# A change to a kernel

A Trainium2 kernel in Tile. Each change is traced through the code before it is run; then its result is given, and at the end why.

## The inputs

From the reference program:

~~~python
D_MODEL = 1024
BATCH = 1
SEQ = 256
DEPTH = 2
N_A = (DEPTH + 1) // 2
N_B = DEPTH // 2
HEAD_DIM = 64
A_GROUPS = 3
A_HEADS_PER_GROUP = 5
A_HEADS = A_GROUPS * A_HEADS_PER_GROUP
A_WIDTH = A_HEADS * HEAD_DIM
DILATED_PATTERNS = ((128, 1), (512, 4), (2048, 16))
QUERY_BLOCK = 128
ROT_DIM = HEAD_DIM // 4
ROPE_THETA = 500000.0
NEG_INF = -1e30
CHUNK = 128
GMLP_HALF = 2 * D_MODEL
GMLP_GROUPS = 8
N_EXPERT_GROUPS = 4
EXPERTS_PER_GROUP = 4
N_EXPERTS = N_EXPERT_GROUPS * EXPERTS_PER_GROUP
TOP_K_INNER = 2
D_EXPERT = 256
EPS = 1e-6
kernel_name = "hybrid_dilated_attn_gmlp_hmoe_encoder"
_drawn_inputs = setup_inputs
def setup_inputs(seed: int = 0) -> dict:
    key = jax.random.key(seed)
    ks = jax.random.split(key, 24)
    f32 = jnp.float32
    def nrm(k, shape, fan_in, s=1.0):
        return jax.random.normal(k, shape, f32) * (s * fan_in ** -0.5)
    def gain(k, shape):
        return 1.0 + 0.02 * jax.random.normal(k, shape, f32)
    D = D_MODEL
    return {
        "x": jax.random.normal(ks[0], (BATCH, SEQ, D), f32),
        "c": jax.random.normal(ks[1], (BATCH, D), f32),
        "norm_mix": gain(ks[2], (DEPTH, D)),
        "norm_ffn": gain(ks[3], (DEPTH, D)),
        "w_ada": nrm(ks[4], (DEPTH, D, 6 * D), D, 0.5),
        "b_ada": 0.01 * jax.random.normal(ks[5], (DEPTH, 6 * D), f32),
        "a_w_qkv": nrm(ks[6], (N_A, D, 3 * A_WIDTH), D),
        "a_w_o": nrm(ks[7], (N_A, A_WIDTH, D), A_WIDTH),
        "b_w_in": nrm(ks[8], (N_B, D, 2 * GMLP_HALF), D),
        "b_v_gain": gain(ks[9], (N_B, GMLP_HALF)),
        "b_w_s": nrm(ks[10], (N_B, GMLP_GROUPS, CHUNK, CHUNK), CHUNK),
        "b_b_s": 1.0 + 0.01 * jax.random.normal(ks[11], (N_B, GMLP_GROUPS, CHUNK), f32),
        "b_w_o": nrm(ks[12], (N_B, GMLP_HALF, D), GMLP_HALF),
        "r_w_group": nrm(ks[13], (DEPTH, D, N_EXPERT_GROUPS), D),
        "r_b_group": 0.01 * jax.random.normal(ks[14], (DEPTH, N_EXPERT_GROUPS), f32),
        "r_w_expert": nrm(ks[15], (DEPTH, N_EXPERT_GROUPS, D, EXPERTS_PER_GROUP), D),
        "r_b_expert": 0.01 * jax.random.normal(ks[16], (DEPTH, N_EXPERT_GROUPS, EXPERTS_PER_GROUP), f32),
        "e_w_gate": nrm(ks[17], (DEPTH, N_EXPERTS, D, D_EXPERT), D),
        "e_w_up": nrm(ks[18], (DEPTH, N_EXPERTS, D, D_EXPERT), D),
        "e_w_down": nrm(ks[19], (DEPTH, N_EXPERTS, D_EXPERT, D), D_EXPERT),
        "final_norm": gain(ks[20], (D,)),
    }
def setup_inputs(seed=0):
    import zlib
    import numpy as np
    out = dict(_drawn_inputs(seed))
    spreads = {}
    factors = {'norm_mix': 4.728,
     'norm_ffn': 3.771,
     'b_ada': 2.864,
     'b_v_gain': 8.0,
     'b_b_s': 8.0,
     'r_b_group': 5.013,
     'r_b_expert': 8.0,
     'final_norm': 2.951}
    for name, (base, spread) in spreads.items():
        noise = np.random.default_rng([zlib.crc32(name.encode()), seed]).standard_normal(out[name].shape)
        drawn = base * np.exp(spread * noise) if base else spread * noise
        out[name] = __import__('jax').numpy.asarray(drawn.astype(out[name].dtype))
    for name, factor in factors.items():
        out[name] = (out[name] * factor).astype(out[name].dtype)
    return out
~~~

## The kernel

This version passes the check below. Parts that the changes do not touch are left out, as marked.

~~~python
from contextlib import ExitStack
import concourse.bass as bass
import concourse.tile as tile
from concourse import mybir
from concourse._compat import with_exitstack
F32 = mybir.dt.float32
F32R = mybir.dt.float32r
BF16 = mybir.dt.bfloat16
I32 = mybir.dt.int32
U32 = mybir.dt.uint32
AF = mybir.ActivationFunctionType
OP = mybir.AluOpType
AX = mybir.AxisListType
PSUM = bass.MemoryType.PSUM
P = 128
D = 1024
T = 256
DC = D // P
NB = T // P
NH = 15
HD = 64
NE = 16
CAP = 32
SL = 2 * CAP
NEG = -1e30
EPS = 1e-6
W8, W4, K1 = 18, 8, 8
W2 = 8
F_Y = (3, 1)
RG = 1
I_LN = 1
W3 = 2
QA = 1
A_B = ((4, 0, 0, 0), (0, 0, 0, 0))
A_C = (1, 4, 6)
A_G = (1, 2, 1, 1, 1)
A_J = (1, 2, 3, 4, 5, 6, 7)
A_V, A_S, A_O = (3, 4, 6, 7), (0, 1, 1, 1, 1, 1, 1, 1, 1, 0, 0, 1, 1), (0, 0, 0, 1, 1, 0, 0, 0)
A_L = (0, 1, 0, 0, 0, 0, 0, 0)
A_E = ((2, 1, 1, 0, 0, 0, 0, 0), (0, 0, 0, 0, 0, 0, 0, 0))
ON_PE = (tuple(range(12, 20)), tuple(range(0, 4)))
C_ID, C_IOTA, C_I16, C_G16, C_COS, C_SIN, C_FOLD, C_N = 0, 128, 160, 176, 192, 208, 224, 256
K_B, K_NORM, K_VG, K_C, K_S, K_N = 0, 96, 128, 144, 152, 160
@with_exitstack
def encoder(ctx: ExitStack, tc: tile.TileContext, a: dict, out: bass.AP, dbg=None):
    nc = tc.nc
    ctx.enter_context(tc.manual_schedule())
    const = ctx.enter_context(tc.tile_pool(name="const", bufs=1))
    w8 = ctx.enter_context(tc.tile_pool(name="w8", bufs=W8))
    w4 = ctx.enter_context(tc.tile_pool(name="w4", bufs=W4))
    k1 = ctx.enter_context(tc.tile_pool(name="k1", bufs=K1))
    sm = ctx.enter_context(tc.tile_pool(name="sm", bufs=3))
    ps = ctx.enter_context(tc.tile_pool(name="ps", bufs=1, space=PSUM))
    def big(name, shape=(P, 2048), dt=F32):
        return w8.tile(list(shape), dt, name=name, tag="w8")
    def mid(name, shape=(P, D), dt=F32):
        return w4.tile(list(shape), dt, name=name, tag="w4")
    def small(name, shape=(P, T), dt=F32):
        return k1.tile(list(shape), dt, name=name, tag="k1")
    def warm(n):
        p = bank("warm")
        for _ in range(n):
            mm(p, zeros.to_broadcast([P, P]), zeros.to_broadcast([P, 512]), start=True, stop=True)
    def load(name, src, shape=(P, 2048)):
        t = big(name, shape)
        nc.sync.dma_start(t, src)
        return t
    def bank(name, shape=(P, 512)):
        return ps.tile(list(shape), F32, name=name, tag="b", bufs=4)
    def bank2(name, shape=(P, 1024)):
        return ps.tile(list(shape), F32, name=name, tag="s", bufs=2)
    mm = nc.tensor.matmul
    V, S, G = nc.vector, nc.scalar, nc.gpsimd
    def rows(src, n):
        return bass.AP(tensor=src.tensor, offset=src.offset, ap=[[0, P], [1, n]])
    X = [const.tile([P, D], F32, name=f"X{b}") for b in range(NB)]
    cact = const.tile([P, D], F32, name="cact")
    cz = const.tile([P, DC, 37], F32, name="cz")
    G.memset(cz, 0.0)
    cst = const.tile([P, C_N], F32, name="cst")
    cols = const.tile([P, K_N], F32, name="cols")
    nc.sync.dma_start(cols, a["cols"])
    nc.sync.dma_start(cst, a["cst"][:, 0:C_N])
    trif = small("trif", (P, P))
# ... lines 85 to 87 left out
    rb = const.tile([P, 48], F32, name="rb")
    ident = cst[:, C_ID:C_ID + P]
    iota = cst[:, C_IOTA:C_IOTA + CAP]
    junk = const.tile([P, 512], BF16, name="junk")
    nhalf = const.tile([P, 1], F32, name="nhalf")
    G.memset(nhalf, -0.5)
    tri = const.tile([P, P], BF16, name="tri")
    G.tensor_copy(tri, trif)
    ones = const.tile([P, 1], BF16, name="ones")
    G.memset(ones, 1.0)
    zeros = const.tile([P, 1], BF16, name="zeros")
    G.memset(zeros, 0.0)
    sg = [const.tile([P, NB, 2, SL], F32, name=f"sg{i}") for i in range(2)]
    for t in sg:
        G.memset(t, 0.0)
    sx = const.tile([P, NB, 2, SL], F32R, name="sx")
    G.memset(sx.bitcast(F32), 0.0)
    modc = [const.tile([P, 48], F32, name=f"modc{l}") for l in range(2)]
    GS = {}
# ... lines 107 to 109 left out
    def ada_cols(l, i):
        if i < 8 and l:
            return (2 * i, 2 * i + 1)
        if i < 8:
            return (i, 8 + i)
        if i < 12:
            return (16 + 2 * (i - 8), 17 + 2 * (i - 8))
        if i < 20:
            return (24 + i - 12, 32 + i - 12)
        return (40 + 2 * (i - 20), 41 + 2 * (i - 20))
    def gains(l, f, j0, j1):
        if (l, f) not in GS:
            GS[l, f] = (const.tile([P, DC], F32, name=f"G{l}{f}"), const.tile([P, DC], F32, name=f"B{l}{f}"))
        g, b = GS[l, f]
        sh, sc = (24, 32) if f else (0, 8)
        kb = K_B + 48 * l
        kn = K_NORM + 16 * l + 8 * f
        for j in [slice(j0, j1)]:
            o = lambda base: slice(base + j0, base + j1)
            V.tensor_tensor(g[:, j], modc[l][:, o(sc)], cols[:, o(kb + sc)], op=OP.add)
            V.scalar_tensor_tensor(g[:, j], g[:, j], 1.0, cols[:, o(kn)], op0=OP.add, op1=OP.mult)
            V.tensor_tensor(b[:, j], modc[l][:, o(sh)], cols[:, o(kb + sh)], op=OP.add)
    def row_gate(l, f):
        ada_upto(24 * l + (24 if f else 12))
        c0 = 40 if f else 16
        col = sm.tile([P, DC], F32, name="gcol")
        V.tensor_tensor(col, modc[l][:, c0:c0 + 8], cols[:, K_B + 48 * l + c0:K_B + 48 * l + c0 + 8], op=OP.add)
        g = mid("gt")
        row_of(g, col)
        gt[l, f] = g
    def row_of(out, col):
        for h in range(2):
            p = bank("pgt", (P, 4, P))
            for j in range(4):
                nc.tensor.transpose(p[:, j, :], col[:, 4 * h + j:4 * h + j + 1].to_broadcast([P, P]), ident)
            S.activation(out[:, h * 512:(h + 1) * 512], p.rearrange("p a b -> p (a b)"), AF.Copy)
    ada_wait = []
    def ada_load(n):
        for _ in range(n):
            l, i = divmod(ada_next[0], 24)
            ada_next[0] += 1
            ada_wait.append((l, i, load("wada", a["w_ada"][l, i])))
    def ada(n, ahead=0):
        for _ in range(n):
            if not ada_wait:
                ada_load(1)
            l, i, w = ada_wait.pop(0)
            if i in ON_PE[l]:
                ada_mm(l, i, w)
            else:
                ada_tile(l, i, w)
                if i == 19 or (l, i) == (1, 7):
                    gains(l, int(i == 19), 0, 8)
        ahead = min(ahead, 24 - ada_next[0] + len(ada_wait))
        if ahead > len(ada_wait):
            ada_load(ahead - len(ada_wait))
    acc, rows_done = {}, []
    def ada_mm(l, i, w):
# ... lines 168 to 179 left out
    def ada_close():
        while rows_done:
            l, r0, n, t = rows_done.pop(0)
            p = bank("pcol", (P, 4, n))
            for q in range(4):
                mm(p[:, q, :], t[:, q * P:(q + 1) * P], cst[:, C_FOLD:C_FOLD + n], start=True, stop=True)
            V.tensor_copy(modc[l][:, 4 * r0:4 * (r0 + n)].rearrange("p (r q) -> p q r", q=4), p)
            if l == 0:
                gains(l, 1, 0, 8)
    def ada_tile(l, i, w):
        for h, c in enumerate(ada_cols(l, i)):
            V.scalar_tensor_tensor(w[:, h * D:(h + 1) * D], w[:, h * D:(h + 1) * D], 1.0, cact, op0=OP.mult, op1=OP.mult,
                                   accum_out=modc[l][:, c:c + 1])
    def ada_upto(n):
        while ada_next[0] - len(ada_wait) < n:
            ada(1)
        ada_close()
    def square(src, n, ss):
        S.activation(junk, src[:, n * 512:(n + 1) * 512], AF.Square, scale=1.0 / 32.0,
                     accum_out=ss[:, n:n + 1])
    def rstd(ss):
        V.scalar_tensor_tensor(ss[:, 2:3], ss[:, 0:1], EPS, ss[:, 1:2], op0=OP.add, op1=OP.add)
        r = sm.tile([P, 1], F32, name="rstd")
        G.tensor_tensor(r, ss[:, 2:3], nhalf, op=OP.pow)
        return r
    def sums():
        return [sm.tile([P, 3], F32, name="ss") for b in range(NB)]
    def turn_x(xT, b, h, eng):
        p = bank("ptr", (P, 4, P))
        for j in range(4):
            nc.tensor.transpose(p[:, j, :], X[b][:, (4 * h + j) * P:(4 * h + j + 1) * P], ident)
        o = xT[:, 4 * h:4 * h + 4, b * P:(b + 1) * P]
        if eng is S:
            S.activation(o, p, AF.Copy)
        else:
            eng.tensor_copy(o, p)
    def turn_all(squares=True):
        xT = big("xT", (P, DC, T))
        for h in range(2):
            for b in range(NB):
                turn_x(xT, b, h, V if h == squares else S)
                if squares and h == 0:
                    square(X[b], 1, fin[b])
        return xT, [rstd(fin[b]) for b in range(NB)]
    def row_scale(rs):
        p = bank("prs", (P, T))
        for b in range(NB):
            nc.tensor.transpose(p[:, b * P:(b + 1) * P], rs[b].to_broadcast([P, P]), ident)
        r = small("rsr")
        V.tensor_copy(r, p)
        return r
    def natural(x):
        return x.rearrange("p (m r) -> p r m", r=2)
    def parity(x):
        return x.rearrange("p (r m) -> p r m", r=2)
    def modulate(l, j, xT, rsr, hx, w, n, done=None):
        g, bb = GS[l, 0]
        t = small("hj")
        if l:
            V.scalar_tensor_tensor(t, xT[:, j, :], g[:, j:j + 1], rsr, op0=OP.mult, op1=OP.mult)
        else:
            V.scalar_tensor_tensor(parity(t), natural(xT[:, j, :]), g[:, j:j + 1], natural(rsr), op0=OP.mult,
                                   op1=OP.mult)
        fresh = not done
        if fresh:
            done = mid("whi", dt=F32R), mid("wlo", dt=F32R)
# ... lines 246 to 252 left out
    def split(w, n, m=P):
        hi, lo = mid("whi", dt=F32R), mid("wlo", dt=F32R)
        S.activation(hi[:m, :n], w, AF.Copy)
        V.tensor_tensor(lo[:m, :n], w, hi[:m, :n].bitcast(F32), op=OP.subtract)
        return hi, lo
    def residual(y, g, b, n):
        sl = slice(n * 512, (n + 1) * 512)
        t = mid("rt", (P, 512))
        V.tensor_tensor(t, y[:, sl], g[:, sl], op=OP.mult)
        V.tensor_tensor(X[b][:, sl], X[b][:, sl], t, op=OP.add)
        if (b, n) == (0, 0):
            fin[:] = sums()
        if n == 0:
            square(X[b], n, fin[b])
    RT = {}
    def router_load(l):
        RT[l] = small("wr", (P, DC, 32))
        nc.sync.dma_start(RT[l], a["w_r"][l])
    def router_prep(l):
        ada_upto(24 * l + 20)
        g, bb = GS[l, 1]
        wr = RT[l]
        wg = const.tile([P, DC, 32], F32, name="wg", tag="wg", bufs=1)
        V.tensor_tensor(wg, wr, g[:, :, None].to_broadcast([P, DC, 32]), op=OP.mult)
        p = bank("plb", (P, 24))
        for k in range(DC):
            mm(p, bb[:, k:k + 1].to_broadcast([P, P]), wr[:, k, 0:24], start=(k == 0), stop=(k == 7))
        lb = sm.tile([P, 24], F32, name="lb", bufs=1)
        V.tensor_tensor(lb, p, rb[:, 24 * l:24 * l + 24], op=OP.add)
        RT[l] = (wg, lb)
    def three(x, w):
        return ((x[0], w[0]), (x[1], w[0]), (x[0], w[1]))
    WTS = {}
    def weights(l, p, part):
        w = WTS.setdefault((l, p), {})
        if part not in w and p < 8:
            w[part] = True
            if part < 2:
                for e in range(2):
                    w[e, part] = load("wgu", a["e_gu"][l, 2 * p + e, part])
            else:
                for e in range(2):
                    w[2, e] = load("wdn", a["e_dn"][l, 2 * p + e], (P, 2, D))
    def attention():
        csil = sm.tile([P, DC], F32, name="csil", bufs=1)
# ... lines 298 to 316 left out
        def acc(b, n):
            return pq[b, n][:, :480] if n < 2 else pk[b][:, (n - 2) * 512:(n - 2) * 512 + 480]
        def project(o, j, w):
            for b in range(NB):
                for i, (x_, w_) in enumerate(three(hx, w)):
                    for n in range(2):
                        mm(o(b, n), x_[:, j, b * P:(b + 1) * P], w_[:, n * 480:(n + 1) * 480],
                           start=(j == 0 and i == 0), stop=(j == 7 and i == 2))
        for j in range(DC):
# ... lines 326 to 333 left out
            for u in range(2):
                project(lambda b, n: acc(b, 2 * u + n), j, ws[u])
        ada_next[0] = DC
        wv = {0: load("wv", a["w_v"][0], (P, 2, 960))}
        vs = {0: split(wv[0][:, 0, :], 960)}
        QK = [big("QK", (P, 30, HD)) for b in range(NB)]
# ... lines 340 to 348 left out
        VV = big("VV", (P, NB, 960))
        QT = [big("QT", (P, 8, T)) for _ in range(2)]
        def rope(b):
            r1, r2 = QK[b][:, :, 0:8], QK[b][:, :, 8:16]
            cos = cst[:, None, C_COS + 8 * b:C_COS + 8 * b + 8].to_broadcast([P, 30, 8])
            sin = cst[:, None, C_SIN + 8 * b:C_SIN + 8 * b + 8].to_broadcast([P, 30, 8])
            t = mid("rope", (P, 4, 30, 8))
            V.tensor_tensor(t[:, 0], r1, cos, op=OP.mult)
            V.tensor_tensor(t[:, 1], r2, sin, op=OP.mult)
            V.tensor_tensor(t[:, 2], r2, cos, op=OP.mult)
            V.tensor_tensor(t[:, 3], r1, sin, op=OP.mult)
            V.tensor_tensor(r1, t[:, 0], t[:, 1], op=OP.subtract)
            V.tensor_tensor(r2, t[:, 2], t[:, 3], op=OP.add)
        def turn_qk(b, u):
            p = bank2("pT", (P, 8, P))
            for c in range(8):
                w = P if c < 7 else HD
                src = QK[b].rearrange("p h d -> p (h d)")[:, u * 960 + c * P:u * 960 + c * P + w]
                nc.tensor.transpose(p[:w, c, :], src, ident)
            sl = slice(b * P, (b + 1) * P)
            S.activation(QT[u][:, 0:7, sl], p[:, 0:7, :], AF.Copy)
            V.tensor_copy(QT[u][:HD, 7, sl], p[:HD, 7, :])
        pav, PT, prob, tot = {}, {}, {}, {}
        mask = []
        def score(s):
            h, qb = divmod(s, 2)
            p = bank2("pS")
            own = slice(qb * P, (qb + 1) * P)
            for g, (c0, keys) in enumerate(((128, slice(0, T)), (512, own), (384, own))):
                i = 3 * h + g
                r = slice((i % 2) * HD, (i % 2) * HD + HD)
                mm(p[:, c0:c0 + keys.stop - keys.start], QT[0][r, i // 2, own], QT[1][r, i // 2, keys],
                   start=True, stop=True)
            return p
        def soften(s, p):
            e = mid("prob", (P, 512))
            mn = sm.tile([P, 1], F32, name="mn")
            V.tensor_tensor_reduce(e, p[:, 128:640], mask[0][:, s % 2, :], -0.125, -NEG, OP.add, OP.min, mn)
            tot[s] = sm.tile([P, 1], F32, name="tot")
            S.activation(e, e, AF.Exp, bias=mn, scale=-1.0, accum_out=tot[s])
            prob[s] = e
        def normalise(s):
            ri = sm.tile([P, 1], F32, name="ri")
            V.reciprocal(ri, tot.pop(s))
            V.tensor_scalar_mul(prob[s], prob[s], ri)
        def turn(s):
            h, qb = divmod(s, 2)
            if qb == 0:
                PT[h] = PT[h - 1] if h % 2 else big("PT", (P, 2, 4, T))
            e = prob.pop(s)
            p = bank("pP", (P, 4, P))
            for c in range(4):
                nc.tensor.transpose(p[:, c, :], e[:, c * P:(c + 1) * P], ident)
            S.activation(PT[h][:, h % 2, :, qb * P:(qb + 1) * P], p, AF.Copy)
# ... lines 403 to 418 left out
                if i % 2 == 1 or i == NH - 1:
                    w = P if i % 2 else HD
                    S.activation(natural(ox[0][:w, c, :]), parity(pav[c][:w, :]), AF.Copy)
                    V.tensor_tensor(natural(ox[1][:w, c, :]), parity(pav[c][:w, :]),
                                    natural(ox[0][:w, c, :].bitcast(F32)), op=OP.subtract)
        for j in range(DC):
            if j + 1 < DC:
                if (j + 1) % 2 == 0:
                    wv[j + 1] = load("wv", a["w_v"][(j + 1) // 2], (P, 2, 960))
                if j == 5:
                    mask.append(load("mask", a["mask"], (P, NB, 512)))
                vs[j + 1] = split(wv[(j + 1) // 2 * 2][:, (j + 1) % 2, :], 960)
            else:
                soften(0, score(0))
            project(lambda b, n: pv[b, n][:, :480], j, vs.pop(j))
            if j < 2:
                rope(j)
            elif 3 <= j < 7:
                turn_qk((j - 3) % 2, (j - 3) // 2)
            if j in A_V:
                ada(1)
            if j == 7:
                ada(0, 3)
        router_load(0)
        nc.sync.dma_start(rb, rows(a["rb"], 48))
        for b in range(NB):
            for n in range(2):
                o = VV[:, b, n * 480:(n + 1) * 480]
                if n:
                    V.tensor_copy(o, pv[b, n][:, :480])
                else:
                    S.activation(o, pv[b, n][:, :480], AF.Copy)
        ox = (big("ohi", (P, 8, T), F32R), big("olo", (P, 8, T), F32R))
        wo = {}
        def load_wo(i):
            if i < 3:
                wo[i] = load("wo", a["w_o"][2 * i * P:(2 * i + 2) * P, :].rearrange("(k p) d -> p k d", p=P), (P, 2, D))
            else:
                wo[i] = big("wo", (P, 2, D))
                nc.sync.dma_start(wo[i][:, 0, :], a["w_o"][6 * P:7 * P, :])
                nc.sync.dma_start(wo[i][:HD, 1, :], a["w_o"][7 * P:7 * P + HD, :])
        def split_wo(c):
            m = P if c < 7 else HD
            return split(wo[c // 2][:m, c % 2, :], D, m)
        y, ws = [], {}
        def project_out(c):
            m = P if c < 7 else HD
            for d in (c, c + 1, c + 2):
                if d < 8 and d not in ws:
                    if d % 2 == 0 and d // 2 not in wo:
                        load_wo(d // 2)
                    ws[d] = split_wo(d)
            if c < 6:
                for b in range(NB):
                    proj_out(y, b, ox, ws[c], c, m, c == 0, False)
        for s in range(1, 13):
            if s < 10:
                p = score(s)
            if A_S[s]:
                ada(1, 3)
            if 2 <= s < 12:
                turn(s - 2)
            if 1 <= s < 11:
                normalise(s - 1)
            if s < 10:
                soften(s, p)
            if s >= 4 and s % 2 == 0:
                values((s - 4) // 2)
            if s in (6, 8):
# ... lines 488 to 496 left out
        for c in range(3, 8):
            project_out(c)
            ada(A_O[c], 3 if c < 7 else 0)
            if c == 4:
                row_gate(0, 0)
                weights(0, 0, 0)
                weights(0, 0, 1)
# ... lines 504 to 506 left out
            if c == 7:
                weights(0, 1, 0)
                weights(0, 1, 1)
                ada_load(4)
        for n in range(2):
            for b in range(NB):
                for c in (6, 7):
                    proj_out(y, b, ox, ws[c], c, P if c < 7 else HD, False, c == 7, (n,))
                residual(y[b], gt[0, 0], b, n)
    def proj_out(y, b, x, w, c, m, first, last, ns=(0, 1)):
        for i, (x_, w_) in enumerate(three(x, w)):
            for n in ns:
                mm(y[b][:, n * 512:(n + 1) * 512], x_[:m, c, b * P:(b + 1) * P], w_[:m, n * 512:(n + 1) * 512],
                   start=(first and i == 0), stop=(last and i == 2))
    IN, INS = {}, {}
    def in_load(j):
        if j not in IN:
            IN[j] = load("win", a["w_in"][j])
    def in_split(j, u):
        if (j, u) not in INS:
            INS[j, u] = split(IN[j][:, u * D:(u + 1) * D], D)
        return INS[j, u]
    def gating():
# ... lines 530 to 535 left out
        def acc(b, n):
            return pq[b, n] if n < 2 else pk[b][:, (n - 2) * 512:(n - 1) * 512]
        win, ws = {}, {}
        def fetch_load(t):
            if t < 8 and t not in win:
                win[t] = load("win", a["w_in"][8 + t])
        def fetch(i):
            if i < 16:
                t = i // 2
                fetch_load(t)
                ws[i] = split(win[t][:, (i % 2) * D:(i % 2 + 1) * D], D)
        wo, wos = {}, {}
        def fetch_o(c):
            if c < 16:
                if c % 2 == 0:
                    wo[c // 2] = load("bwo", a["b_wo"][c // 2], (P, 2, D))
                wos[c] = split(wo[c // 2][:, c % 2, :], D)
        for j in range(DC):
# ... lines 554 to 559 left out
            if j in A_J:
                ada(1)
            wj = modulate(1, j, xT, rsr, hx, IN[j][:, 0:D], D, INS.get((j, 0)))
            wj.append(in_split(j, 1))
            for u in range(2):
                for b in range(NB):
                    for i, (x_, w_) in enumerate(three(hx, wj[u])):
                        for n in range(2):
                            mm(acc(b, 2 * u + n), x_[:, j, b * P:(b + 1) * P], w_[:, n * 512:(n + 1) * 512],
                               start=(j == 0 and i == 0), stop=(j == 7 and i == 2))
        vv = [big("vv") for b in range(NB)]
        gx = ([big("ghi", (P, 8, T), F32R) for _ in range(2)], [big("glo", (P, 8, T), F32R) for _ in range(2)])
        st = [sm.tile([P, 4, 6], F32, name="bst") for b in range(NB)]
        fetch(0)
        fetch(1)
        for n in range(4):
            for b in range(NB):
                S.activation(vv[b][:, n * 512:(n + 1) * 512], acc(b, n), AF.Gelu)
                V.bn_stats(st[b][:, n, :], vv[b][:, n * 512:(n + 1) * 512])
        def layer_norm():
            mv = [sm.tile([P, 2], F32, name="bmv") for b in range(NB)]
            r = [sm.tile([P, 2], F32, name="lrs") for b in range(NB)]
            for b in range(NB):
                V.bn_aggr(mv[b], st[b].rearrange("p a b -> p (a b)"))
                V.tensor_scalar_add(r[b][:, 0:1], mv[b][:, 1:2], EPS)
                G.tensor_tensor(r[b][:, 1:2], r[b][:, 0:1], nhalf, op=OP.pow)
            for b in range(NB):
                V.tensor_scalar(vv[b], vv[b], mv[b][:, 0:1], r[b][:, 1:2], op0=OP.subtract, op1=OP.mult)
        ada(A_G[0])
        wb = big("wb", (P, 2, 8, P))
        wsb, bsb = wb[:, 0], wb[:, 1]
        nc.sync.dma_start(wsb, a["w_s"])
        row_of(bsb.rearrange("p a b -> p (a b)"), cols[:, K_S:K_S + 8])
        uT = {}
        held = []
        def gate_split():
            while held:
                c, tf = held.pop(0)
                hi = gx[0][c // 8][:, c % 8, :]
                S.activation(hi, tf, AF.Copy)
                V.tensor_tensor(gx[1][c // 8][:, c % 8, :], tf, hi.bitcast(F32), op=OP.subtract)
        def gate_chunk(c):
            gate_split()
            p = bank("pvs", (P, T))
            for b in range(NB):
                mm(p[:, b * P:(b + 1) * P], vv[b][:, c * P:(c + 1) * P], wsb[:, c // 2, :], start=True, stop=True)
            t = small("gch", (P, NB, P))
            V.scalar_tensor_tensor(t, p.rearrange("p (b q) -> p b q", b=NB), cols[:, K_VG + c:K_VG + c + 1],
                                   bsb[:, c // 2:c // 2 + 1, :].to_broadcast([P, NB, P]), op0=OP.mult, op1=OP.add)
            tf = t.rearrange("p b q -> p (b q)")
            V.tensor_tensor(tf, tf, uT[c // 4][:, c % 4, :], op=OP.mult)
            held.append((c, tf))
        for n in range(4):
            pu = [bank("pu", (P, 2, T)) for _ in range(2)]
            for q in range(4):
                i = 4 * n + q
                fetch(i + 2)
                if i == I_LN:
                    layer_norm()
                if i >= 14:
                    fetch_o(i - 14)
                w = ws.pop(i)
                for k in range(2):
                    kc = 2 * q + k
                    for f in range(4):
                        for u, (x_, w_) in enumerate(three(hx, w)):
                            mm(pu[f // 2][:, f % 2, :], w_[:, k * 512 + f * P:k * 512 + (f + 1) * P], x_[:, kc, :],
                               start=(kc == 0 and u == 0 and f % 2 == 0), stop=(kc == 7 and u == 2),
                               skip_group_check=True)
                if n > 0:
                    gate_chunk(4 * (n - 1) + q)
                if A_G[1 + n] > q // 2 and q % 2 == QA:
                    ada(1)
            uT[n] = mid("uT", (P, 4, T))
            for u in range(2):
                S.activation(uT[n][:, 2 * u:2 * u + 2, :], pu[u], AF.Gelu)
        y = [bank2("y") for b in range(NB)]
        for c in range(16):
            fetch_o(c + 2)
            if c in (0, 2, 3, 4):
                gate_chunk(12 if c == 0 else 11 + c)
            elif c in (1, 5):
                gate_split()
            xg = (gx[0][c // 8], gx[1][c // 8])
            for b in range(NB):
                if c < 14:
                    proj_out(y, b, xg, wos[c], c % 8, P, c == 0, False)
            if c in A_C:
                ada(min(1, 48 + len(ada_wait) - ada_next[0]))
            if c == 9:
                row_gate(1, 0)
            if c == 8:
                router_load(1)
# ... lines 653 to 661 left out
    def experts(l):
# ... lines 663 to 676 left out
        def low(b):
            V.scalar_tensor_tensor(xlo[:, b, :], X[b], rs[b], xhi[:, b, :].bitcast(F32), op0=OP.mult,
                                   op1=OP.subtract)
        pt = bank("plt", (P, NB, 32))
        L = sm.tile([P, NB, 24], F32, name="L", bufs=1)
        for b in range(NB):
            mm(pt[:, b, :], lt[:, b * P:(b + 1) * P], cst[:, C_FOLD:C_FOLD + 32], start=True, stop=True)
        ada(A_B[l][0])
        if l == 0:
            ada_load(3)
        y = [bank2("y") for b in range(NB)]
        fills = [(b, n) for b in range(NB) for n in range(2)]
        def fill(k):
            for _ in range(k):
                b, n = fills.pop(0)
                sl = slice(n * 512, (n + 1) * 512)
                if l:
                    mm(y[b][:, sl], ident, X[b][:, sl], start=True, stop=False, skip_group_check=True)
                else:
                    mm(y[b][:, sl], zeros.to_broadcast([P, P]), zeros.to_broadcast([P, 512]), start=True, stop=False,
                       skip_group_check=True)
        def gate_at(i):
            if RG == i:
                row_gate(l, 1)
        if l:
            fill(F_Y[0])
        gate_at(0)
        for b in range(NB):
            V.scalar_tensor_tensor(L[:, b, :], pt[:, b, 0:24], rs[b], lb, op0=OP.mult, op1=OP.add)
        m8 = sm.tile([P, 2, NB, 8], F32, name="m8", bufs=1)
        i8 = sm.tile([P, 2, NB, 8], U32, name="i8", bufs=1)
        for b in range(NB):
            V.max(m8[:, 0, b, :], L[:, b, 0:8])
        for b in range(NB):
            V.max_index(i8[:, 0, b, :], m8[:, 0, b, :], L[:, b, 0:8])
        i16 = cst[:, None, C_I16:C_I16 + 16].to_broadcast([P, NB, NE])
        g16 = cst[:, None, C_G16:C_G16 + 16].to_broadcast([P, NB, NE])
        ls = sm.tile([P, NB, NE], F32, name="ls", bufs=1)
        V.tensor_tensor(ls, g16, i8[:, 0, :, 0:1].to_broadcast([P, NB, NE]), op=OP.not_equal)
        V.scalar_tensor_tensor(ls, ls, NEG, L[:, :, 8:24], op0=OP.mult, op1=OP.add)
        for b in range(NB):
            V.max(m8[:, 1, b, :], ls[:, b, :])
        for b in range(NB):
            V.max_index(i8[:, 1, b, :], m8[:, 1, b, :], ls[:, b, :])
        oh = sm.tile([P, 2, NB, NE], F32, name="oh", bufs=1)
        for k in range(2):
            V.tensor_tensor(oh[:, k], i16, i8[:, 1, :, k:k + 1].to_broadcast([P, NB, NE]), op=OP.is_equal)
        a16 = sm.tile([P, NB, NE], BF16, name="a16", bufs=1)
        V.tensor_tensor(a16, oh[:, 0], oh[:, 1], op=OP.add)
        pr = bank("pr", (P, NB, NE))
        for b in range(NB):
# ... lines 728 to 738 left out
        rk = sm.tile([P, NB, NE], F32, name="rk", bufs=1)
        V.tensor_tensor(rk, pr, a16, op=OP.mult)
        sel = mid("sel", (P, NB, NE, CAP), F32R)
        for h in range(2):
            for b in range(NB):
                es = slice(8 * h, 8 * h + 8)
                V.tensor_tensor(sel[:, b, es, :], iota[:, None, :].to_broadcast([P, 8, CAP]),
                                rk[:, b, es, None].to_broadcast([P, 8, CAP]), op=OP.is_equal)
            if h == 0:
                low(1)
        mb = sm.tile([P, NB, 8], F32, name="mb", bufs=1)
        V.tensor_reduce(mb, pc.rearrange("p b (q e) -> p b q e", e=2), axis=AX.X, op=OP.max)
        def weigh(p):
            t = sg[p % 2]
            es = slice(2 * p, 2 * p + 2)
            for b in range(NB):
                G.tensor_tensor(t[:, b, :, b * CAP:(b + 1) * CAP], sel[:, b, es, :].bitcast(F32),
                                gf[:, b, es, None].to_broadcast([P, 2, CAP]), op=OP.mult)
            return t
        xeT, pgu = {}, {}
        def gather(o, d0, d1):
            pg = {}
            for d in range(d0, d1):
                if d % 4 == 0:
                    xeT[o, d // 4] = big("xeT", (P, 4, 8, SL))
                pg[d] = bank("pg", (P, 8, SL))
            for xi, b, x_ in ((0, 0, xhi), (0, 1, xhi), (1, 0, xlo), (1, 1, xlo)):
                for d in range(d0, d1):
                    mm(pg[d][:, :, b * CAP:(b + 1) * CAP], x_[:, b, d * P:(d + 1) * P],
                       sel[:, b, 8 * o:8 * o + 8, :], start=(b == 0 and xi == 0), stop=(xi == 1),
                       skip_group_check=True)
            for d in range(d0, d1):
                t = xeT[o, d // 4][:, d % 4]
                if d % 2:
                    S.activation(t, pg[d], AF.Identity, bias=bb[:, d:d + 1], scale=g[:, d:d + 1])
                else:
                    V.tensor_scalar(t, pg[d], g[:, d:d + 1], bb[:, d:d + 1], op0=OP.mult, op1=OP.add)
        def gate_up(p, o, x):
            n = 512 // len(o)
            for i, t in enumerate(o):
                for k in range(DC):
                    for e in range(2):
                        c = (k % 4) * 512 + i * n
                        mm(t[e * SL:(e + 1) * SL, 0:n], x(k, e), WTS[l, p][e, k // 4][:, c:c + n],
                           start=(k == 0), stop=(k == 7), skip_group_check=True)
        def slots(src, t=None):
            t = bank("pst", (P, T)) if t is None else t[:, 0:T]
            for b in range(NB):
                nc.tensor.transpose(t[:, b * P:(b + 1) * P], src[:, b].rearrange("p e c -> p (e c)"), ident)
            gs_ = sm.tile([P, 1], F32, name="gs", bufs=4)
            S.activation(junk[:, :T], t, AF.Copy, accum_out=gs_)
            st = small("ST", dt=F32R)
            V.tensor_scalar(st, t, 0.0, None, op0=OP.is_gt)
            return gs_, st
        def activate(gate, up, gs_):
            s = small("silu")
            S.activation(s, gate, AF.Silu)
            V.scalar_tensor_tensor(s, up, gs_, s, op0=OP.mult, op1=OP.mult)
            return s
        def turn(s, t=None):
            t = bank("pat", (P, 2, P)) if t is None else t[:, 0:T].rearrange("p (f q) -> p f q", f=2)
            for f in range(2):
                nc.tensor.transpose(t[:, f, :], s[:, f * P:(f + 1) * P], ident)
            o = small("atT", (P, 2, P))
            V.tensor_copy(o, t)
            return o
        def down(p, at, ts=(None, None), Y=None, last=False):
            hi, lo, w = Y or (mid("yhi", dt=F32R), mid("ylo", dt=F32R), mid("yw"))
            for n in range(2):
                t = bank("pd") if ts[n] is None else ts[n]
                for f in range(2):
                    for e in range(2):
# ... lines 811 to 814 left out
                V.tensor_tensor(w[:, sl], t, gt[l, 1][:, sl], op=OP.mult)
                if not last or n == 0:
                    S.activation(hi[:, sl], w[:, sl], AF.Copy)
                if not last:
                    V.tensor_tensor(lo[:, sl], w[:, sl], hi[:, sl].bitcast(F32), op=OP.subtract)
            if last:
                sl = slice(0, 512)
                V.tensor_tensor(lo[:, sl], w[:, sl], hi[:, sl].bitcast(F32), op=OP.subtract)
            return hi, lo, w
        def scatter(st, Y, first, last, bs=(0, 1), ns=(0, 1)):
            for b in bs:
                for xi in range(2):
                    for n in ns:
                        mm(y[b][:, n * 512:(n + 1) * 512], st[:, b * P:(b + 1) * P],
                           Y[xi][:, n * 512:(n + 1) * 512], start=(first and xi == 0),
                           stop=(last and xi == 1), skip_group_check=True)
        def extra(p):
            v = nc.values_load(nx[0:1, p:p + 1], min_val=0, max_val=3)
            with tc.If(v > 0):
                rx = sm.tile([P, NB, 2], F32, name="rx", bufs=1)
                V.tensor_copy(rx, rk[:, :, 2 * p:2 * p + 2])
                with tc.For_i(0, v, 1):
                    V.tensor_scalar_add(rx, rx, -float(CAP))
                    gx = small("gx", (P, NB, 2, SL))
                    for b in range(NB):
                        V.tensor_tensor(sx[:, b, :, b * CAP:(b + 1) * CAP], iota[:, None, :].to_broadcast([P, 2, CAP]),
                                        rx[:, b, :, None].to_broadcast([P, 2, CAP]), op=OP.is_equal)
                    for b in range(NB):
                        V.tensor_tensor(gx[:, b], sx[:, b].bitcast(F32),
                                        gf[:, b, 2 * p:2 * p + 2, None].to_broadcast([P, 2, SL]), op=OP.mult)
                    sxf = sx.rearrange("p b e c -> p b (e c)")
                    xr = mid("xr")
                    tx = [bank("px") for _ in range(3)]
                    for n in range(2):
                        t = tx[n]
                        for b in range(NB):
                            for xi, x_ in enumerate((xhi, xlo)):
                                mm(t, sxf[:, b, :], x_[:, b, n * 512:(n + 1) * 512], start=(b == 0 and xi == 0),
                                   stop=(b == 1 and xi == 1))
                        if n:
                            V.tensor_copy(xr[:, n * 512:(n + 1) * 512], t)
                        else:
                            S.activation(xr[:, n * 512:(n + 1) * 512], t, AF.Copy)
                    Y = mid("yhi", dt=F32R), mid("ylo", dt=F32R), mid("yw")
                    xe = Y[2].rearrange("p (d s) -> p d s", d=DC)
                    for h in range(2):
# ... lines 861 to 863 left out
                        for j in range(4):
                            d = 4 * h + j
                            if h:
                                V.tensor_scalar(xe[:, d, :], t[:, j, :], g[:, d:d + 1], bb[:, d:d + 1],
                                                op0=OP.mult, op1=OP.add)
                            else:
                                S.activation(xe[:, d, :], t[:, j, :], AF.Identity, bias=bb[:, d:d + 1],
                                             scale=g[:, d:d + 1])
                    gs_, st = slots(gx, tx[1])
                    gate_up(p, (tx[2], tx[0]), lambda k, e: xe[:, k, e * SL:(e + 1) * SL])
                    Y = down(p, turn(activate(tx[2][:, 0:T], tx[0][:, 0:T], gs_), tx[1]), (tx[0], tx[2]), Y)
                    for n in range(2):
# ... lines 876 to 881 left out
        for d in range(0, 8, 2):
            gather(0, d, d + 2)
        mc = sm.tile([P, 2, 8], F32, name="mc", bufs=1)
        V.tensor_tensor(mc[:, 0, :], mb[:, 0, :], mb[:, 1, :], op=OP.max)
        nx = sm.tile([P, 8], I32, name="nx", bufs=1)
        V.tensor_scalar(mc[:, 1, :], mc[:, 0, :], CAP + 0.5, None, op0=OP.is_gt)
        V.scalar_tensor_tensor(mc[:, 1, :], mc[:, 0, :], 2 * CAP + 0.5, mc[:, 1, :], op0=OP.is_gt, op1=OP.add)
        V.scalar_tensor_tensor(nx, mc[:, 0, :], 3 * CAP + 0.5, mc[:, 1, :], op0=OP.is_gt, op1=OP.add)
        z = sm.tile([P, NB, 5], F32, name="z", bufs=1)
        V.tensor_tensor(z[:, :, 0:4], L[:, :, 0:4], m8[:, 0, :, 0:1].to_broadcast([P, NB, 4]), op=OP.subtract)
        V.tensor_tensor(z[:, :, 4:5], m8[:, 1, :, 1:2], m8[:, 1, :, 0:1], op=OP.subtract)
        S.activation(z, z, AF.Exp)
        dn = sm.tile([P, 2, NB], F32, name="dn", bufs=1)
        V.tensor_reduce(dn[:, 0, :], z[:, :, 0:4], axis=AX.X, op=OP.add)
        V.tensor_scalar_add(dn[:, 1, :], z[:, :, 4], 1.0)
        V.reciprocal(dn, dn)
        V.tensor_tensor(dn[:, 0, :], dn[:, 0, :], dn[:, 1, :], op=OP.mult)
        V.tensor_tensor(dn[:, 1, :], dn[:, 0, :], z[:, :, 4], op=OP.mult)
        for k in range(2):
            V.tensor_tensor(oh[:, k], oh[:, k], dn[:, k, :, None].to_broadcast([P, NB, NE]), op=OP.mult)
        gf = sm.tile([P, NB, NE], F32, name="gate", bufs=1)
        V.tensor_tensor(gf, oh[:, 0], oh[:, 1], op=OP.add)
        nxt = None
        sgn = weigh(0)
        ada(A_B[l][3])
        prev = None
        for p in range(8):
            ada(A_E[l][p])
            if l == 0:
                ada_load(A_L[p])
            pgu[p] = bank("pgu")
            gate_up(p, [pgu[p]], lambda k, e: xeT[p // 4, k // 4][:, k % 4, 2 * (p % 4) + e, :])
            weights(l, p + 1, 2)
            if p == 0:
                nxt = slots(sgn)
                sgn = weigh(1)
            gs_, st = nxt
            if p > 3:
                weights(l, p + 2, 0)
            if l == 1 and p == 7:
                FN.append(load("fn", rows(a["fn"], D), (P, D)))
            extra(p)
            weights(l, p + 2, 0)
            weights(l, p + 2, 1)
            act = activate(pgu[p][:, 0:T], pgu[p][:, T:2 * T], gs_)
            if p + 1 < 8:
                nxt = slots(sgn)
                if p + 2 < 8:
                    sgn = weigh(p + 2)
            if p < 4:
                gather(1, 2 * p, 2 * p + 2)
            if prev:
                scatter(*prev, False, False, (0,))
            at = turn(act)
            if prev:
                scatter(*prev, False, False, (1,))
            prev = (st, down(p, at, last=p == 7))
        if l == 0:
            in_load(0)
            ada_load(1)
            in_split(0, 0)
        st, Y = prev
        for b in range(NB):
            s = st[:, b * P:(b + 1) * P]
            mm(y[b][:, 0:512], s, Y[0][:, 0:512], start=False, stop=False, skip_group_check=True)
            mm(y[b][:, 512:D], s.bitcast(F32), Y[2][:, 512:D], start=False, stop=True,
               skip_group_check=True)
            mm(y[b][:, 0:512], s, Y[1][:, 0:512], start=False, stop=True, skip_group_check=True)
        (store if l else refresh)(y)
    def refresh(y):
        fin[:] = sums()
        for b in range(NB):
            for n in range(2):
                sl = slice(n * 512, (n + 1) * 512)
                V.tensor_tensor(X[b][:, sl], y[b][:, sl], X[b][:, sl], op=OP.add)
                square(X[b], n, fin[b])
    def store(y):
# ... lines 959 to 963 left out
        r = [sm.tile([P, 1], F32, name="rstd") for b in range(NB)]
        for b in range(NB):
            V.tensor_scalar_add(ss[b][:, 1:2], ss[b][:, 0:1], EPS)
            G.tensor_tensor(r[b], ss[b][:, 1:2], nhalf, op=OP.pow)
            V.tensor_tensor(z[:, b, :], y[b], FN[0], op=OP.mult)
        for b in range(NB):
# ... lines 970 to 984 left out
def _layout(np, i):
    f = lambda n: np.asarray(i[n])
    ada = f("w_ada").transpose(0, 2, 1).reshape(2, 6, DC, P, D)
    tiles = []
    for s in (0, 3):
        tiles.append(np.stack([ada[:, s], ada[:, s + 1]], axis=3))
        if s == 0:
            tiles[0][1, 4:8] = ada[1, 1].reshape(4, 2, P, D).transpose(0, 2, 1, 3)
        tiles.append(ada[:, s + 2].reshape(2, 4, 2, P, D).transpose(0, 1, 3, 2, 4))
    w_ada = np.concatenate(tiles, axis=1).reshape(2, 24, P, 2 * D)
    w_row = f("w_ada").reshape(2, 2, 4, P, 12, 512).transpose(0, 4, 1, 3, 2, 5).reshape(2, 24, P, 2 * D)
# ... lines 996 to 1013 left out
    rb = np.concatenate([f("r_b_group"), np.full((2, 4), NEG, np.float32), f("r_b_expert").reshape(2, 16)],
                        axis=1).reshape(1, 48)
    col = lambda v, n: v.reshape(n, P).T
    cols = np.concatenate([col(f("b_ada").reshape(-1), 96)]
                          + [col(f(n)[l], DC) for l in range(2) for n in ("norm_mix", "norm_ffn")]
                          + [col(f("b_v_gain")[0], 16), col(f("c")[0], DC),
                             col(f("b_b_s").reshape(-1), 8)], axis=1)
    cst = np.zeros((P, C_N + P), np.float32)
    cst[:, C_ID:C_ID + P] = np.eye(P)
    k = np.arange(P)
    cst[:, C_N:C_N + P] = k[:, None] <= k[None, :]
    cst[:, C_IOTA:C_IOTA + CAP] = np.arange(1, CAP + 1)
    cst[:, C_I16:C_I16 + 16] = np.arange(16)
    cst[:, C_G16:C_G16 + 16] = np.arange(16) // 4
    inv = np.float32(500000.0) ** (-np.arange(0, 16, 2, dtype=np.float32) / np.float32(16))
    t = np.arange(T).reshape(P, 2).T.reshape(-1)
    ang = t.astype(np.float32)[:, None] * inv[None, :]
    cst[:, C_COS:C_COS + 16] = np.cos(ang).reshape(NB, P, 8).transpose(1, 0, 2).reshape(P, 16)
    cst[:, C_SIN:C_SIN + 16] = np.sin(ang).reshape(NB, P, 8).transpose(1, 0, 2).reshape(P, 16)
    cst[:, C_FOLD:C_FOLD + 32] = k[:, None] % 32 == np.arange(32)[None, :]
    d = t[:, None] - t[None, :]
    own = [slice(b * P, (b + 1) * P) for b in range(NB)]
    ok = [np.concatenate([np.abs(d[o]) <= 64, d[o, o] % 16 == 0, d[o, o] % 4 == 0], axis=1) for o in own]
    mask = np.where(np.stack(ok, axis=1), np.float32(0), np.float32(NEG))
    r = dict(x=f("x")[0], w_ada=w_ada, w_qk=w_qk, w_v=w_v, w_o=w_o, w_in=w_in, w_s=w_s,
             b_wo=b_wo, e_gu=e_gu, e_dn=e_dn, w_r=w_r, rb=rb, fn=f("final_norm").reshape(1, D), cols=cols, cst=cst,
             mask=mask)
    return {n: np.ascontiguousarray(v) for n, v in r.items()}
def kernel(**inputs):
    import numpy as np
    import concourse.bacc as bacc
    from concourse.bass_utils import run_bass_kernel_spmd
    arrays = _layout(np, inputs)
    nc = bacc.Bacc("TRN2", target_bir_lowering=False, num_devices=1)
    a = {n: nc.dram_tensor(n, v.shape, F32, kind="ExternalInput").ap() for n, v in arrays.items()}
    out = nc.dram_tensor("out", (T, D), F32, kind="ExternalOutput").ap()
    with tile.TileContext(nc) as tc:
        encoder(tc, a, out)
    r = run_bass_kernel_spmd(nc, [arrays], core_ids=[0])
    return r.results[0]["out"].reshape(1, T, D)
~~~

## The check

Each version is built for the chip and then run in the instruction-level simulator with its race detector on. The run must end, and the outputs must be finite and agree with the reference within bounds. A version can fail by a data race, a semaphore race, a deadlock, NaN or inf, wrong values, a read of memory that it has not written, or a refusal by the build. The simulator fills memory that was never written with NaN and refuses most reads of bytes that still belong to an earlier tile. Tile gives a tile its slot at its first write; tiles of one tag take their slots in the order in which the code first writes them, while other ready work may be reordered; a deadlock over slots is found when the kernel is built. The race detector takes semaphore waits and drains, with what follows from them, as order. Queue order serves between TensorE's matmuls and transposes, except in the row-tile case below; on another engine it does not order a compute instruction's write after an earlier compute instruction's read, whatever the distance. It also counts as data races, when nothing orders them, two engines on one PSUM bank and 32-partition quadrant, reads included; two matmuls from different row tiles of one tiling mode into one bank and quadrant; and two Pool instructions in which different Q7 cores both read or both write the same 16 partitions, the cores being counted from each operand's start partition. A wait on an engine's compute instruction covers its earlier compute instructions. Most reads of SBUF or PSUM bytes last written under another tensor's name are refused, padding included.

## Change 1, to the kernel above

~~~diff
--- before.py
+++ after.py
@@ -30,14 +30,13 @@
 RG = 1
 I_LN = 1
 W3 = 2
-QA = 1
 A_B = ((4, 0, 0, 0), (0, 0, 0, 0))
-A_C = (1, 4, 6)
-A_G = (1, 2, 1, 1, 1)
+A_C = (1, 3, 5, 6)
+A_G = ((0, 3), (1, 1), (2, 1), (3, 1))
 A_J = (1, 2, 3, 4, 5, 6, 7)
-A_V, A_S, A_O = (3, 4, 6, 7), (0, 1, 1, 1, 1, 1, 1, 1, 1, 0, 0, 1, 1), (0, 0, 0, 1, 1, 0, 0, 0)
+A_V, A_S, A_O = (2, 3, 4, 5), (0, 1, 1, 1, 1, 1, 1, 1, 1, 0, 0, 1, 1), (0, 0, 0, 1, 1, 0, 0, 0)
 A_L = (0, 1, 0, 0, 0, 0, 0, 0)
-A_E = ((2, 1, 1, 0, 0, 0, 0, 0), (0, 0, 0, 0, 0, 0, 0, 0))
+A_E = ((1, 2, 1, 0, 0, 0, 0, 0), (0, 0, 0, 0, 0, 0, 0, 0))
 ON_PE = (tuple(range(12, 20)), tuple(range(0, 4)))
 C_ID, C_IOTA, C_I16, C_G16, C_COS, C_SIN, C_FOLD, C_N = 0, 128, 160, 176, 192, 208, 224, 256
 K_B, K_NORM, K_VG, K_C, K_S, K_N = 0, 96, 128, 144, 152, 160
@@ -129,13 +128,17 @@
             V.tensor_tensor(g[:, j], modc[l][:, o(sc)], cols[:, o(kb + sc)], op=OP.add)
             V.scalar_tensor_tensor(g[:, j], g[:, j], 1.0, cols[:, o(kn)], op0=OP.add, op1=OP.mult)
             V.tensor_tensor(b[:, j], modc[l][:, o(sh)], cols[:, o(kb + sh)], op=OP.add)
-    def row_gate(l, f):
+    gcol = {}
+    def gate_col(l, f):
         ada_upto(24 * l + (24 if f else 12))
         c0 = 40 if f else 16
-        col = sm.tile([P, DC], F32, name="gcol")
-        V.tensor_tensor(col, modc[l][:, c0:c0 + 8], cols[:, K_B + 48 * l + c0:K_B + 48 * l + c0 + 8], op=OP.add)
+        gcol[l, f] = sm.tile([P, DC], F32, name="gcol")
+        V.tensor_tensor(gcol[l, f], modc[l][:, c0:c0 + 8], cols[:, K_B + 48 * l + c0:K_B + 48 * l + c0 + 8], op=OP.add)
+    def row_gate(l, f):
+        if (l, f) not in gcol:
+            gate_col(l, f)
         g = mid("gt")
-        row_of(g, col)
+        row_of(g, gcol[l, f])
         gt[l, f] = g
     def row_of(out, col):
         for h in range(2):
@@ -437,7 +440,10 @@
                 turn_qk((j - 3) % 2, (j - 3) // 2)
             if j in A_V:
                 ada(1)
+            if j == 5:
+                S.activation(sm.tile([P, 1], F32, name="tot"), nhalf, AF.Exp)
             if j == 7:
+                gate_col(0, 0)
                 ada(0, 3)
         router_load(0)
         nc.sync.dma_start(rb, rows(a["rb"], 48))
@@ -585,7 +591,7 @@
                 G.tensor_tensor(r[b][:, 1:2], r[b][:, 0:1], nhalf, op=OP.pow)
             for b in range(NB):
                 V.tensor_scalar(vv[b], vv[b], mv[b][:, 0:1], r[b][:, 1:2], op0=OP.subtract, op1=OP.mult)
-        ada(A_G[0])
+        ada(1)
         wb = big("wb", (P, 2, 8, P))
         wsb, bsb = wb[:, 0], wb[:, 1]
         nc.sync.dma_start(wsb, a["w_s"])
@@ -628,7 +634,7 @@
                                skip_group_check=True)
                 if n > 0:
                     gate_chunk(4 * (n - 1) + q)
-                if A_G[1 + n] > q // 2 and q % 2 == QA:
+                if (n, q) in A_G:
                     ada(1)
             uT[n] = mid("uT", (P, 4, T))
             for u in range(2):
@@ -773,10 +779,12 @@
                     S.activation(t, pg[d], AF.Identity, bias=bb[:, d:d + 1], scale=g[:, d:d + 1])
                 else:
                     V.tensor_scalar(t, pg[d], g[:, d:d + 1], bb[:, d:d + 1], op0=OP.mult, op1=OP.add)
-        def gate_up(p, o, x):
+        def gate_up(p, o, x, between=None):
             n = 512 // len(o)
             for i, t in enumerate(o):
                 for k in range(DC):
+                    if between and k == 7:
+                        between()
                     for e in range(2):
                         c = (k % 4) * 512 + i * n
                         mm(t[e * SL:(e + 1) * SL, 0:n], x(k, e), WTS[l, p][e, k // 4][:, c:c + n],
@@ -906,14 +914,20 @@
         ada(A_B[l][3])
         prev = None
         for p in range(8):
-            ada(A_E[l][p])
-            if l == 0:
-                ada_load(A_L[p])
+            if p:
+                ada(A_E[l][p])
+                if l == 0:
+                    ada_load(A_L[p])
+                first = None
+            else:
+                def first():
+                    nonlocal nxt
+                    nxt = slots(sgn)
+                    ada(A_E[l][0])
             pgu[p] = bank("pgu")
-            gate_up(p, [pgu[p]], lambda k, e: xeT[p // 4, k // 4][:, k % 4, 2 * (p % 4) + e, :])
+            gate_up(p, [pgu[p]], lambda k, e: xeT[p // 4, k // 4][:, k % 4, 2 * (p % 4) + e, :], first)
             weights(l, p + 1, 2)
             if p == 0:
-                nxt = slots(sgn)
                 sgn = weigh(1)
             gs_, st = nxt
             if p > 3:
@@ -924,11 +938,13 @@
             weights(l, p + 2, 0)
             weights(l, p + 2, 1)
             act = activate(pgu[p][:, 0:T], pgu[p][:, T:2 * T], gs_)
+            if p == 0:
+                gather(1, 0, 2)
             if p + 1 < 8:
                 nxt = slots(sgn)
                 if p + 2 < 8:
                     sgn = weigh(p + 2)
-            if p < 4:
+            if 0 < p < 4:
                 gather(1, 2 * p, 2 * p + 2)
             if prev:
                 scatter(*prev, False, False, (0,))
~~~

### Trace

1. Hunks in diff order.
- Constants: `QA` goes. `A_C` becomes (1,3,5,6), `A_G` becomes a set of (n,q) pairs, `A_V` becomes (2,3,4,5), and `A_E[0]` goes from (2,1,1,…) to (1,2,1,…). These move `wada` consumption, tag `w8`, 18 slots.
- `gate_col` is split from `row_gate`: tag `gcol`, 3 slots.
- Attention: a dummy `Exp` into a `tot` tile at j==5, and `gate_col(0, 0)` at j==7.
- Gating: `ada(1)` replaces `ada(A_G[0])`, and `(n, q) in A_G` replaces the count test.
- `gate_up` gets `between`, called at k==7.
- Experts, p==0: `first()` runs `slots(sgn)` and `ada(A_E[l][0])` inside `gate_up`.
- Experts, p==0: `gather(1, 0, 2)` moves ahead of the next `slots`.

2. Are all 48 ada tiles still consumed in time? `ada_next[0] = DC` gives 8. `A_V` adds 4, giving 12, reached at j=5. `A_S` has ones at s=1..8, 11 and 12, giving 22, and `A_O` gives 24. Experts(0): `A_B` 4 gives 28, and `A_E` 1+2+1 gives 32. Gating: `A_J` 7 gives 39, `ada(1)` 40, four pairs 44, four of `A_C` 48. Every total equals the old one. `row_gate(1,0)` needs 36 at c==9, which is met.

3. Does `gate_col(0, 0)` read written columns? It runs `ada_upto(12)` at 12 consumed, so no trip is made. Tiles 8 to 11 write columns 16..23 through `accum_out=modc[l][:, c:c + 1]`, and those are the columns read. It is ahead of `ada(0, 3)`, which still loads 12, 13, 14. The `gcol` tile lives to `row_gate` at c==4, and no other `gcol` comes between in the printed lines. Closed by `ada_cols` for i<12.

4. `row_gate(0,0)` no longer reaches `ada_close` at c==4. Is a close lost? `router_prep(0)` calls `ada_upto(20)`, which ends in `ada_close()`. Its call site and the tag of the held row tile are in left-out lines, so this place gives no verdict. For layer 1, `row_gate(0,1)` is not in `gcol`, so it still closes.

5. Dummy `Exp`: input `nhalf`, written by `G.memset(nhalf, -0.5)`; the output is a [P,1] SBUF tile with no reader. ScalarE takes both operands. Its slot is free after the write, and `tot[0]` first appears at j==7. Nothing there fails.

6. `first()`: `nonlocal nxt` binds to `nxt = None` in `experts`, and `sgn` is still `weigh(0)`, since `sgn = weigh(1)` runs after `gate_up`. The transposes go to a separate `pst` bank, so the open sums in `pgu[0]` keep their written-bits; the Trainium skill's PSUM page limits the clear to the bank being written. `len(o)` is 1, so k==7 calls it once. In `extra`, `between` is None. ada tile (1,4) is not in `ON_PE[1]`, so it is VectorE work only. Closed.

7. `w8` slots in experts(0), p==0: how many are live, with one fewer `wada` consumed? Held on entry to the loop:
- `xhi` and `xlo`: 2. Their allocation is left out, but they index as [P, 2, 1024], which is 8 KiB each. `w8` takes 18·8=144 KiB, `w4` 32 KiB and `k1` 8 KiB. `X` takes 8 KiB, `cact` 4 KiB, and the further const tiles several more. Another 16 KiB beside them would leave no room under about 208 KiB, so they belong to `w8`.
- `xeT[0,0]` and `xeT[0,1]`: 2.
- `wgu` for p=0 and p=1: 8, loaded at c==4 and c==7.
- `wdn` for p=0: 2. The call is left out, but the printed loop only loads part 2 for p+1, while `down(0)` and `extra(0)` need it.
- `wada` (1,4), (1,5), (1,6): 3, from `ada_load(3)`. The four from c==7 were consumed by `ada(A_B[l][0])`.
The sum is 17.

8. Old walk at p==0: `ada(2)` gives 15. `weights(l, 1, 2)` gives 17. `gate_up` and `extra(0)` finish the four `wgu` of p=0, giving 13. `weights(l, 2, 0)` and `(…, 1)` give 17. `gather(1, 0, 2)` makes `xeT[1, 0]`, which is 18, exactly `W8`. At the end `down` releases two, giving 16. At p=1: ada −1, `ada_load(1)` +1, `wdn` +2 = 18, `wgu` −4 +4 = 18, `down` −2 = 16. At p=2: 15, 17, 13, 17, then `xeT[1,1]` 18. The count agrees with a passing kernel that just fits, and meets 18 several times.

9. New walk at p==0: `ada(1)` gives 16. `wdn` of p=1 gives 18. The four `wgu` of p=0 go, giving 14. `wgu` of p=2 gives 18. Then `xeT[1, 0]` asks for a nineteenth slot. All 18 are held: `xhi`, `xlo`, two `xeT`, four `wgu` of p=1, four of p=2, two `wdn` of p=0, two of p=1, and `wada` (1,5), (1,6).

10. Can any of the 18 be released without the nineteenth write?
- `wada` (1,5) and (1,6): `ada(2)` at p=1, on VectorE, behind the d=0 evacuation `V.tensor_scalar(t, pg[d], …)`, which is itself the first write of `xeT[1,0]`.
- `wdn` of p=0: `down(0)` on TensorE, which needs `at = turn(act)`. Its `V.tensor_copy(o, t)` also follows that evacuation on VectorE.
- `wgu` and `wdn` of p=1, `xhi`/`xlo`, `xeT[0,*]`: uses at p=1 or later on TensorE.
The Trainium skill's TensorE page has VectorE as a strict FIFO, and `tc.manual_schedule()` is entered at the top. The evacuation waits on releases that wait on instructions behind it.

11. Could a reordering lift the copy of `turn` ahead? The banks bind too. `pg[0]` and `pg[1]` stay held, the ScalarE evacuation of d=1 also writes `xeT[1,0]`, and behind it on ScalarE is the `accum_out=gs_` copy of `slots`. Of the four `b` banks `pst` and `pat` take the other two, with `pd` twice to follow. An escape would need VectorE reordered; with the manual schedule that looks unlikely. The uncertainty left is the unseen `xhi`/`xlo` allocation and the order the builder keeps.

12. Remaining places: `A_V` earlier and `A_C` at c=3 and 5 each load and consume one `wada` at once; gating's `(0,1)` pair only disappears. The early `gather(1,0,2)` reads `sel`, `xhi` and `xlo`, all still live. No race is seen.

13. Weighing: names, columns and PSUM groups hold. The fault is the changed `A_E[0][0]`: one `wada` more stays live across `gather(1, 0, 2)`, and the `w8` demand becomes 19 for 18 slots, with every release behind the blocked write. The forecast is a slot deadlock, found at the build.

Verdict before the run: it deadlocks (chance of passing: 21 in 100).

### Result

The version deadlocked.

~~~text
DeadlockException: Deadlock detected!
Tile xeT_1698 (needed by I-1710, InstActivation from kernel.py::779) is waiting for a slot of tag 'w8' of pool 'w8' (bufs=18); all of that tag's slots are held by wada_1381, wada_1383, wdn_1248, wdn_1250, wdn_1546, wdn_1548, wgu_1252, wgu_1254, wgu_1256, wgu_1258, wgu_1687, wgu_1689, wgu_1691, wgu_1693, xeT_1448, xeT_1473, xhi_1351, xlo_1352.
If the tiles on a line above must be live at the same time, raise bufs= for their tag or give some of them another tag.
  line 1066, in kernel: with tile.TileContext(nc) as tc:
~~~

## Trying a fix

Step 9 found it: `xeT_1698`, asked for by I-1710 at line 779, is the nineteenth tile against `bufs=18`. The holders include `wada_1381` and `wada_1383`. `A_E[0][0]` of 1 set it off; consuming two at p==0 restores one slot.

~~~diff
--- before.py
+++ after.py
@@ -37,5 +37,5 @@
 A_V, A_S, A_O = (2, 3, 4, 5), (0, 1, 1, 1, 1, 1, 1, 1, 1, 0, 0, 1, 1), (0, 0, 0, 1, 1, 0, 0, 0)
 A_L = (0, 1, 0, 0, 0, 0, 0, 0)
-A_E = ((1, 2, 1, 0, 0, 0, 0, 0), (0, 0, 0, 0, 0, 0, 0, 0))
+A_E = ((2, 1, 1, 0, 0, 0, 0, 0), (0, 0, 0, 0, 0, 0, 0, 0))
 ON_PE = (tuple(range(12, 20)), tuple(range(0, 4)))
 C_ID, C_IOTA, C_I16, C_G16, C_COS, C_SIN, C_FOLD, C_N = 0, 128, 160, 176, 192, 208, 224, 256
~~~

Both `ada` calls now stand inside `first()`, ahead of the gather. The count runs 17, 15, 17, 13, 17 and reaches 18 with `xeT[1, 0]`, as in step 8; p==1 starts from 16 as before. The total stays 32 after experts(0). There is no spare slot, and the moved `wada` use in gating and the close of layer 0 rest partly on left-out lines, so a hidden second fault remains possible but looks less likely than a pass. Chance of passing: 82 in 100.

The patched version passed the check.

The run confirms that the build no longer deadlocks and that the outputs agree; it was not run on a chip. The patch cures the fault for the check and gives up only the move of one `wada` tile's consumption from p==0 to p==1. "Both `ada` calls now stand inside `first()`" is wrong: it holds one call, `ada(A_E[l][0])`, which consumes two tiles. The other hunks were not tested alone.

## Why change 1 failed

The rule comes from the code and the message: tag `w8` has `W8` = 18 slots, and a tile keeps its slot until its last use. Before the change, `A_E[0][0]` of 2 freed two `wada` tiles before `gather(1, 0, 2)`, so that its first write into `xeT[1, 0]` took the last slot. In the failing version the `wada` tiles left over go only at p=1, and the p=0 `wdn` only after `down`, behind `turn(act)`; that ordering is likely what closes the cycle.

On a chip. The build stops while the instructions are being ordered, so no program exists and nothing reaches a chip.

The trace in hindsight. The forecast was right, and step 9 decided it. Step 2 is false at "Every total equals the old one": before the `A_C` calls gating reached 45 and now 44, with three then four `A_C` calls; the end, 48, agrees. Step 4 is false at "For layer 1, `row_gate(0,1)`": the first index is the layer, so that is layer 0. Steps 10 and 11 lean on VectorE's d=0 evacuation and an unseen meaning of `manual_schedule`; the message names the ScalarE one at d=1. Step 7 inferred the left-out `xhi`, `xlo` and `wdn` allocations. The failing run settles those holders, and that the builder found no way round. The patched version passed with the gather still early, so one slot was what it lacked.

To carry over. When a change moves the consumption of prefetched tiles later, recount the tag's live tiles at each following first write. Where they would exceed its slots, ask whether any holder can be released without that write.
